# A change to a kernel

A Trainium2 kernel in raw Bass. Each change is traced through the code before it is run; then its result is given, and at the end why.

## The inputs

From the reference program:

~~~python
D_MODEL = 1024
BATCH = 1
SEQ = 256
DEPTH = 1
CHUNK = 64
Q_BLOCK = 128
DSA_HEADS = 8
DSA_HEAD_DIM = D_MODEL // DSA_HEADS
IDX_HEADS = 8
IDX_DIM = 64
IDX_TOPK_MAX = 256
GLA_HEADS = 4
GLA_DK = D_MODEL // 2 // GLA_HEADS
GLA_DV = D_MODEL // GLA_HEADS
GATE_RANK = 16
GATE_TAU = 16.0
N_EXPERTS = 32
TOP_K = 4
D_FF = D_MODEL
SWIGLU_LIMIT = 7.0
SWIGLU_ALPHA = 1.702
EXPERT_BLOCK = 128
EPS = 1e-6
IN_SIZES = (DSA_HEADS * DSA_HEAD_DIM, DSA_HEADS * DSA_HEAD_DIM, DSA_HEADS * DSA_HEAD_DIM,
            IDX_HEADS * IDX_DIM, IDX_DIM, IDX_HEADS,
            GLA_HEADS * GLA_DK, GLA_HEADS * GLA_DK, GLA_HEADS * GLA_DV, GLA_HEADS * GLA_DV,
            GATE_RANK, D_MODEL, D_MODEL)
IN_WIDTH = sum(IN_SIZES)
kernel_name = 'hybrid_dsa_gla_moe_adaln_block'
_drawn_inputs = setup_inputs
def setup_inputs(seed: int = 0) -> dict:
    key = jax.random.key(seed)
    ks = jax.random.split(key, 24)
    D = D_MODEL
    def nrm(k, shape, scale):
        return jax.random.normal(k, shape, jnp.float32) * scale
    return {
        'x': nrm(ks[0], (BATCH, SEQ, D), 1.0),
        'c': nrm(ks[1], (BATCH, D), 1.0),
        'w_ada': nrm(ks[2], (DEPTH, D, 6 * D), D ** -0.5),
        'b_ada': nrm(ks[3], (DEPTH, 6 * D), 0.02),
        'norm1_g': 1.0 + nrm(ks[4], (DEPTH, D), 0.02),
        'w_in': nrm(ks[5], (DEPTH, D, IN_WIDTH), D ** -0.5),
        'w_gate_lr': nrm(ks[6], (DEPTH, GATE_RANK, GLA_HEADS * GLA_DK), GATE_RANK ** -0.5),
        'b_gate': nrm(ks[7], (DEPTH, GLA_HEADS * GLA_DK), 0.1),
        'gla_norm_g': 1.0 + nrm(ks[8], (DEPTH, GLA_DV), 0.02),
        'w_branch_a': nrm(ks[9], (DEPTH, DSA_HEADS * DSA_HEAD_DIM, D), (DSA_HEADS * DSA_HEAD_DIM) ** -0.5),
        'w_branch_b': nrm(ks[10], (DEPTH, GLA_HEADS * GLA_DV, D), (GLA_HEADS * GLA_DV) ** -0.5),
        'w_out': nrm(ks[11], (DEPTH, D, D), D ** -0.5),
        'norm2_g': 1.0 + nrm(ks[12], (DEPTH, D), 0.02),
        'router_w': nrm(ks[13], (DEPTH, D, N_EXPERTS), D ** -0.5),
        'router_b': nrm(ks[14], (DEPTH, N_EXPERTS), 0.01),
        'w_gate_up': nrm(ks[15], (DEPTH, N_EXPERTS, D, 2 * D_FF), D ** -0.5),
        'b_gate_up': nrm(ks[16], (DEPTH, N_EXPERTS, 2 * D_FF), 0.02),
        'w_down': nrm(ks[17], (DEPTH, N_EXPERTS, D_FF, D), D_FF ** -0.5),
        'b_down': nrm(ks[18], (DEPTH, N_EXPERTS, D), 0.02),
        'final_g': 1.0 + nrm(ks[19], (D,), 0.02),
    }
def setup_inputs(seed=0):
    import zlib
    import numpy as np
    out = dict(_drawn_inputs(seed))
    spreads = {}
    factors = {'gla_norm_g': 3.889,
     'b_gate_up': 6.732,
     'b_down': 8.0,
     'final_g': 7.897,
     'router_b': 3.764}
    for name, (base, spread) in spreads.items():
        noise = np.random.default_rng([zlib.crc32(name.encode()), seed]).standard_normal(out[name].shape)
        drawn = base * np.exp(spread * noise) if base else spread * noise
        out[name] = __import__('jax').numpy.asarray(drawn.astype(out[name].dtype))
    for name, factor in factors.items():
        out[name] = (out[name] * factor).astype(out[name].dtype)
    return out
~~~

## The kernel

This version passes the check below. Parts that the changes do not touch are left out, as marked.

~~~python
import itertools
import math
from contextlib import ExitStack
import concourse.bass as bass
from concourse import mybir
F32 = mybir.dt.float32
I32 = mybir.dt.int32
BF16 = mybir.dt.bfloat16
ALU = mybir.AluOpType
ACT = mybir.ActivationFunctionType
AX = mybir.AxisListType
ds = bass.ds
P = 128
CHUNK = 64
EPS = 1e-6
IDX_DIM = 64
GATE_TAU = 16.0
TOP_K = 4
# ... lines 19 to 23 left out
PAD = -2.0e38
SLOTS = 64
PLAN = (
# ... lines 27 to 44 left out
NUMBER = {name: n for n, (name, _) in enumerate(PLAN)}
# ... lines 46 to 59 left out
def hybrid_block(nc, x, c, w_ada, b_ada, norm1_g, w_in, w_gate_lr, b_gate, gla_norm_g, w_branch_a, w_branch_b, w_out,
                 norm2_g, router_w, router_b, w_gate_up, b_gate_up, w_down, b_down, final_g, out):
    _, T, D = x.shape
    TT, KT = T // P, D // P
# ... lines 64 to 66 left out
    DV = D // GH
    NCH = T // CHUNK
    RANK = w_gate_lr.shape[1]
    E = w_gate_up.shape[1]
# ... lines 71 to 84 left out
    with ExitStack() as ctx:
        KB = 1024
        base = 16512
        def sb(name, at_kb, shape, dt=F32):
            return nc.alloc_sbuf_tensor_at(name, shape, dt, offset=base + int(at_kb * KB))
        def sem(name):
            return ctx.enter_context(nc.semaphore(name))
# ... lines 92 to 102 left out
        S = [None, sb("S1", 72, [P, GH * DV]), sb("S2", 84, [P, GH * DV]), sb("S3", 92, [P, GH * DV])]
# ... lines 104 to 112 left out
        h2 = sb("h2", 112, [P, TT, D])
# ... lines 114 to 121 left out
        yb = sb("yb", 144, [P, TT, D])
        bgu = sb("bgu", 144, [3 * E, 2 * D])
        xn = sb("xn", 152, [P, TT, D])
        rel = [sb(f"rel{i}", 152 + 2 * i, [P, 512]) for i in range(2)]
# ... lines 126 to 132 stand in the diff
        prob = [sb(f"prob{i}", 168 + 2 * i, [P, 512]) for i in range(4)]
        probT = [sb(f"probT{i}", 176 + 2 * i, [P, 512]) for i in range(4)]
        gt1 = sb("gt1", 168, [P, D])
        sc2g = sb("sc2g", 172, [P, D])
        sh2 = sb("sh2", 176, [P, D])
# ... lines 138 to 144 left out
        fgb = sb("fgb", 190, [P, D])
        ident = sb("ident", 194, [P, P])
        ones = sb("ones", 194.5, [P, P])
        before = sb("before", 195, [P, P])
# ... lines 149 to 181 left out
        rs = small("rs", [P, 8])
        rt_a = small("rt_a", [P, 8])
        rt_b = small("rt_b", [P, 8])
        lg = sb("lg", 184, [P, TT, E + TOP_K])
# ... lines 186 to 188 left out
        chosen = sb("chosen", 189, [P, TT, 3, E])
# ... lines 190 to 192 left out
        slot_id = sb("slot_id", 186.25, [P, TT, E])
        blocks = sb("blocks", 186.5, [P, E])
        blk_t = sb("blk_t", 186.75, [P, E])
# ... lines 196 to 202 stand in the diff
        cb = small("cb", [P, E])
        first_used = small("first_used", [1, 1], I32)
        table = small("table", [1, 2 * (MAXB + 1) + 2 * E + 1], I32)
# ... lines 206 to 209 left out
        place_of = small("place_of", [3 * E, E])
        key_row = sb("key_row", 187, [P, E])
        ranks = sb("ranks", 188, [P, TT, E])
        dump = sb("dump", 188.75, [3 * E, E])
        over_col = sb("over_col", 187.25, [3 * E, T // SLOTS])
        by_rank = sb("by_rank", 149.25, [E, E])
        blocks_w = sb("blocks_w", 132, [E, 3 * E])
# ... lines 217 to 219 left out
        blocks_col, key_col, rank_col, place_col, place16, first_col, first1, end_col = (
# ... lines 221 to 230 left out
        part = [sb(f"part{i}", at, [P, TT, D], BF16) for i, at in enumerate((120, 124, 190))]
        left = [sb("left0", 132, [P, D]), sb("left1", 138, [P, D])]
        slot_no = sb("slot_no", 146.5, [P, SLOTS])
        weighed = sb("weighed", 140, [P, D])
        zrow = sb("zrow", 148.25, [1, 512], BF16)
# ... lines 236 to 240 left out
        actT = sb("actT", 140, [P, 4, P])
        ysb = sb("ysb", 142, [P, 512])
        sel = sb("sel", 144, [P, TT, SLOTS])
# ... lines 244 to 251 stand in the diff
        ident16 = small("ident16", [P, P], BF16)
        selwT = sb("selwT", 145.5, [P, T])
        wT = sb("wT", 147, [P, P])
        esel = sb("esel", 148, [3 * E, SLOTS], BF16)
# ... lines 256 to 259 left out
        bank = [ctx.enter_context(nc.psum_tensor(f"bank{i}", [P, 512], F32)) for i in range(8)]
        sum_bank = [[bank[6], bank[7]], [bank[0], bank[1]]]
        gu_bank = [bank[4], bank[3]]
        x_bank, a_bank = bank[2], bank[5]
        tile_full = sem("tile_full")
        out_act = sem("out_act")
        out_dve = sem("out_dve")
# ... lines 267 to 269 left out
        g2_in, fg_in, brow_in = sem("g2_in"), sem("fg_in"), sem("brow_in")
        modq_ready = sem("modq_ready")
        pool_step, dve_step, act_step = sem("pool_step"), sem("dve_step"), sem("act_step")
        consts_ready = sem("consts_ready")
        gain1_ready = sem("gain1_ready")
        csig_ready, silc_ready, xss_ready, xvar_ready, xroot_ready, xn_ready = (
            sem(n) for n in ("csig_ready", "silc_ready", "xss_ready", "xvar_ready", "xroot_ready", "xn_ready"))
        softp_ready, gsum_ready, gexp_ready, gdiff_ready, gdec_ready, kd_ready = (
            sem(n) for n in ("softp_ready", "gsum_ready", "gexp_ready", "gdiff_ready", "gdec_ready", "kd_ready"))
        rel_used, at_masked, s_ready = sem("rel_used"), sem("at_masked"), sem("s_ready")
        nmx_ready, exp_ready, prob_ready, gsig_ready = sem("nmx_ready"), sem("exp_ready"), sem("prob_ready"), sem("gsig_ready")
        oss_ready, ovar_ready, oroot_ready, yb_ready = (sem(n) for n in ("oss_ready", "ovar_ready", "oroot_ready", "yb_ready"))
        merged_ready, x2_ready, x2ss_ready, x2var_ready, x2root_ready, h2_ready = (
            sem(n) for n in ("merged_ready", "x2_ready", "x2ss_ready", "x2var_ready", "x2root_ready", "h2_ready"))
        ranks_ready, places_ready, wt_full, wt_out = (sem(n) for n in ("ranks_ready", "places_ready", "wt_full", "wt_out"))
        rneg_ready, rexp_ready, chosen_ready, wts_ready, tables_ready = (
            sem(n) for n in ("rneg_ready", "rexp_ready", "chosen_ready", "wts_ready", "tables_ready"))
        unit_landed = [sem(f"unit_landed{n}") for n in range(6)]
        gu_in = [sem(f"gu_in{j}") for j in range(8)]
# ... lines 289 to 296 stand in the diff
        part_ready = [sem(f"part{i}_ready") for i in range(3)]
        left_ready, gate_ready, esel_ready, wpart_ready, scaled_act, scaled_dve = (
            sem(n) for n in ("left_ready", "gate_ready", "esel_ready", "wpart_ready", "scaled_act", "scaled_dve"))
        sel_ready, gath_full, gx_out, gxT_full, xg_out = (
            sem(n) for n in ("sel_ready", "gath_full", "gx_out", "gxT_full", "xg_out"))
        selw_ready, selwT_full, selw_out = sem("selw_ready"), sem("selwT_full"), sem("selw_out")
        gu_full, gcl_ready, ucl_ready, sig_ready, gs_ready, act_ready = (
            sem(n) for n in ("gu_full", "gcl_ready", "ucl_ready", "sig_ready", "gs_ready", "act_ready"))
        actT_full, actT_out, y_full, y_out, sc_full = (
            sem(n) for n in ("actT_full", "actT_out", "y_full", "y_out", "sc_full"))
        numbers_ready, zrow_ready = sem("numbers_ready"), sem("zrow_ready")
        ident16_ready, ypart_ready = sem("ident16_ready"), [sem(f"ypart{i}_ready") for i in range(3)]
        yrest_ready = [sem(f"yrest{i}_ready") for i in range(3)]
        iota_ready, add_done, last_full = sem("iota_ready"), sem("add_done"), sem("last_full")
# ... lines 311 to 317 stand in the diff
            if name.startswith("sum"):
                eng.wait_ge(modq_ready, int(name[3:]) + 1)
            else:
                wait_tile(eng, name)
        def wait_out(eng, name):
            eng.wait_ge(out_act if TAKER[name] == "A" else out_dve, OUT_COUNT[name])
        class Steps:
# ... lines 325 to 331 left out
            def settle(self):
                self.eng.wait_ge(*self.last)
        block = ctx.enter_context(nc.Block())
        @block.sync
        def _(sp):
            def load_expert_piece(e, j):
                if j < 8:
                    w = w_gate_up[0, e, (j // 2) * 2 * P:(j // 2 + 1) * 2 * P, :].rearrange("(p r) n -> p r n", r=2)
                    sp.dma_start(gu_slot[j][:], w[:, j % 2, :]).then_inc(gu_in[j], 16)
                else:
                    i = j - 8
                    w = w_down[0, e, (i // 2) * 4 * P:(i // 2 + 1) * 4 * P, :].rearrange("(p r) n -> p r n", r=4)
                    sp.dma_start(dn_slot[i][:], w[:, 2 * (i % 2):2 * (i % 2) + 2, :]).then_inc(dn_in[i], 16)
            def land(e, n):
                w, rows, r = ((w_gate_up, slice(n * 2 * P, (n + 1) * 2 * P), 2) if n < 4 else
                              (w_down, slice((n - 4) * 4 * P, (n - 3) * 4 * P), 4))
                src = w[0, e, rows, :] if isinstance(e, int) else w[0, ds(e, 1), rows, :].rearrange("a p n -> (a p) n")
                sp.dma_start(landing[n % 3][:].rearrange("p a n -> p (a n)"),
                             src.rearrange("(p r) n -> p (r n)", r=r)).then_inc(unit_landed[n], 16)
            for n, (kind, i, last) in enumerate(PIECES):
                if n >= NP2:
                    wait_read(sp, PIECES[n - NP2][2])
                sp.dma_start(piece[n % NP2][:], piece_source(kind, i)).then_inc(piece_in[n % NP2], 16)
                if n == 3:
                    sp.dma_start(wsm[:, :, 0:96], columns(w_in, col["ki"], 96)).then_inc(wsm_in, 16)
                    sp.dma_start(wsm[:, :, 96:P], columns(w_in, col["lr"], 32)).then_inc(wsm_in, 16)
                if n == 4:
                    for i in range(2):
                        sp.dma_start(wgl[64 * i:64 * i + RANK, :], w_gate_lr[0, :, 2 * i * P:2 * (i + 1) * P]).then_inc(wgl_in, 16)
                if n == 7:
# ... lines 362 to 368 stand in the diff
            for q in (3, 0, 1, 2):
# ... lines 370 to 379 stand in the diff
                return sp.value_load(table_x[0:1, place:place + 1] if isinstance(place, int) else table_x[0:1, ds(place, 1)], min_val=0, max_val=E - 1)
            sp.wait_ge(gath_full, 1)
            sp.wait_ge(left_ready, TT)
            land(E - 1, 2)
            for n in range(3, 6):
                sp.wait_ge(second_unit_in_place[n - 3], 32)
                land(E - 1, n)
            sp.wait_ge(tables_ready, 1)
            def land_first_half(place):
                expert = expert_at(sp.snap(place + 1))
                for n in range(3):
                    sp.wait_ge(second_unit_in_place[n + 3], 16 * place + 16)
# ... lines 392 to 413 left out
            for t, q in ((0, 0), (1, 0), (1, 1)):
                cols_ = slice(512 * q, 512 * q + 512)
# ... lines 416 to 419 left out
        def _(pool):
# ... lines 421 to 445 left out
                                             pattern=[[0, 2 * GH], [1, CHUNK]], channel_multiplier=-1), at_masked)
            wait_tile(pool, "ya3")
            pool.dma_start(sc2g[:], norm2_g[0:1, :].to_broadcast([P, D])).then_inc(g2_in, 16)
# ... lines 449 to 456 stand in the diff
            for i in range(4):
                q = i // 2
                pool.dma_start(bd[E * i:E * (i + 1), :], b_down[0, :, 512 * q:512 * q + 512]).then_inc(bd_in, 16)
            wait_out(pool, "ab3")
            pool.dma_start(shift_store[:], sh2[0:1, :]).then_inc(shift_out, 16)
            pool.wait_ge(shift_out, 16)
            pool.dma_start(shc[:], shift_store[0].rearrange("(k p) -> p k", p=P), allow_slow_non_contiguous=True).then_inc(shc_in, 16)
# ... lines 464 to 495 left out
            step.settle()
            step(nc.gpsimd.tensor_tensor(bd[:], bd[:], gt2q[:], ALU.mult), gate_ready)
# ... lines 498 to 503 stand in the diff
            for i in range(2):
                step.settle()
                step(nc.gpsimd.tensor_tensor(wrest[:], wrest[:] if i else wts[:], wparts[:, i, :, :], ALU.subtract))
                step.settle()
# ... lines 508 to 515 left out
            pool.wait_ge(first_count_ready, 1)
# ... lines 517 to 522 left out
        def _(act):
# ... lines 524 to 587 left out
            step(A(decay[:].rearrange("p h n -> p (h n)"), gsum[:].rearrange("p h n -> p (h n)"), ACT.Exp,
                   scale=1.0 / GATE_TAU), gdec_ready)
# ... lines 590 to 615 left out
            def take_ya(i):
                t, half = divmod(i, 2)
# ... lines 618 to 647 left out
            def take_T(dst, kind, i):
                t, half = divmod(i, 2)
                take(f"{kind}{i}", (dst[:, 4 * half:4 * half + 4, t * P:(t + 1) * P],
                                    tile(f"{kind}{i}")[:].rearrange("p (h q) -> p h q", h=4), ACT.Copy, {}))
# ... lines 652 to 666 left out
            def norm_root(t):
                act.wait_ge(x2var_ready, t + 1)
                step(A(root[:, t:t + 1], sqe[:, t:t + 1], ACT.Sqrt), x2root_ready)
            def take_partial(t):
                take(f"rp{t}", (rpart[:, t * P:(t + 1) * P], tile(f"rp{t}")[:, 0:P], ACT.Copy, {}))
            def round_part(i, t):
# ... lines 673 to 679 stand in the diff
            norm_root(0)
            round_part(0, 0)
# ... lines 682 to 694 stand in the diff
                step(A(eexp[:, t, :], lg[:, t, 0:E], ACT.Exp, bias=nr8[:, t:t + 1]), rexp_ready)
            round_part(0, 1)
            act.wait_ge(gath_full, 1)
            step(A(gx[:], x_bank[:], ACT.Copy), gx_out)
# ... lines 699 to 702 left out
            A(wT[:], x_bank[:, 0:P], ACT.Copy).then_inc(wt_out, 1)
            act.wait_ge(tables_ready, 1)
            act.wait_ge(part_ready[2], TT)
            nb = act.value_load(table_n, min_val=E, max_val=MAXB)
            def act_block(g1_, g2_):
                act.wait_ge(gu_full, g1_)
                A(sig[:], gu_bank[0][:], ACT.Sigmoid, scale=ALPHA).then_inc(sig_ready, 1)
# ... lines 710 to 737 left out
            for q in range(2):
                cols_ = slice(512 * q, 512 * q + 512)
# ... lines 740 to 743 left out
        def _(dve):
            V = nc.vector
            step = Steps(dve, dve_step)
            def chain(ins, signal=None):
                step(ins, signal)
                step.settle()
            def inverse_root(n, count, seen, var_ready, root_ready, first=0, done=None):
                c_ = slice(first, first + n)
                dve.wait_ge(*seen)
                chain(V.tensor_scalar(sqe[:, c_], sq[:, c_], 1.0 / count, EPS, ALU.mult, ALU.add), var_ready)
                dve.wait_ge(root_ready, 1 if n > 1 else first + 1)
                chain(V.reciprocal(rt_a[:, c_], root[:, c_]))
                chain(V.tensor_tensor(rt_b[:, c_], rt_a[:, c_], rt_a[:, c_], ALU.mult))
                chain(V.tensor_tensor(rt_b[:, c_], rt_b[:, c_], sqe[:, c_], ALU.mult))
                chain(V.tensor_scalar(rt_b[:, c_], rt_b[:, c_], -0.5, 1.5, ALU.mult, ALU.add))
                chain(V.tensor_tensor(rs[:, c_], rt_a[:, c_], rt_b[:, c_], ALU.mult), done)
# ... lines 760 to 770 left out
            def take_xT(i):
                t, half = divmod(i, 2)
# ... lines 773 to 831 left out
            def state(*numbers):
                for half, n in itertools.product(range(2), numbers):
# ... lines 834 to 837 left out
                    for j in range(2):
                        h = 2 * half + j
                        src = tile(name)[:, j * DV:(j + 1) * DV]
                        dst = S[n][:, h * DV:(h + 1) * DV]
# ... lines 842 to 850 left out
            def logits(g):
                if g < 2:
                    n, w, t = 4, P, 0
                else:
                    n, w, t = 2, T, 1
                if g >= 4:
                    wait_tile(dve, f"pt{g - 4}")
                wait_tile(dve, f"lg{g}")
                L = prob[g % 4][:].rearrange("p (h s) -> p h s", h=n)
                chain(V.scalar_tensor_tensor(L, tile(f"lg{g}")[:].rearrange("p (h s) -> p h s", h=n), float(P) ** -0.5,
                                             keep[t][:].unsqueeze(1).to_broadcast([P, n, w]), ALU.mult, ALU.add), out_dve)
                chain(V.tensor_reduce(mx[:, 4 * g:4 * g + n], L, AX.X, ALU.max))
                chain(V.tensor_scalar(nmx[:, 4 * g:4 * g + n], mx[:, 4 * g:4 * g + n], -1.0, None, ALU.mult), nmx_ready)
# ... lines 864 to 870 left out
            def gate(i):
                cc, t = divmod(i, TT)
                dst = yb[:, t, 512 * cc:512 * cc + 512]
                dve.wait_ge(gsig_ready, i + 1)
                chain(V.tensor_tensor(dst, tile(f"gb{i}")[:], dst, ALU.mult), out_dve)
                dst = dst.rearrange("p (h v) -> p h v", h=2)
# ... lines 877 to 895 left out
            for i in range(4):
                t, half = divmod(i, 2)
                for j in range(2):
                    h = 2 * half + j
                    dst = yb[:, t, h * DV:(h + 1) * DV]
# ... lines 901 to 905 left out
            def take_sum(r):
                cols_ = slice(512 * (r % 2), 512 * (r % 2) + 512)
                dst = (gt1, sh2, sc2g)[r // 2][:, cols_]
# ... lines 909 to 922 left out
            def take_wb(i):
                m = mergedT[:, 2 * i:2 * i + 2, :].rearrange("p a b -> p (a b)")
                wait_tile(dve, f"wb{i}")
# ... lines 926 to 928 left out
            def take_wo(i):
# ... lines 930 to 932 left out
                chain(V.tensor_tensor(tmp[:], tile(f"wo{i}")[:], gt1[:, 512 * cc:512 * cc + 512], ALU.mult), out_dve)
                chain(V.tensor_tensor(x2[t][cc][:], xv, tmp[:], ALU.add), x2_ready)
                cols_ = slice(512 * cc, 512 * cc + 512)
                step(V.tensor_tensor(h2[:, t, cols_] if t else u0[:, cols_], x2[t][cc][:], sc2g[:, cols_], ALU.mult), u_ready)
# ... lines 937 to 948 stand in the diff
                dve.wait_ge(piece_in[n % NP2], 16 * (n // NP2 + 1))
                if r >= 2:
                    wait_tile(dve, f"ab{r - 2}")
# ... lines 952 to 989 left out
            take_gate()
            dve.wait_ge(row_full, 1)
# ... lines 992 to 998 stand in the diff
                    step(V.tensor_tensor(part[2][:, t, :], left[t][:], part[1][:, t, :], ALU.subtract), part_ready[2])
                else:
                    chain(V.tensor_tensor(left[t][:], h2[:, t, :], part[0][:, t, :], ALU.subtract), left_ready)
# ... lines 1002 to 1007 left out
            step(V.memset(zrow[:], 0.0), zrow_ready)
            subtract_part(1, 0)
# ... lines 1010 to 1020 stand in the diff
                chain(V.match_replace(lgw[:, t, :], r8[:, t, :], lg[:, t, :], GONE))
                step(V.tensor_scalar(chosen[:, t, :, :], lgw[:, t:t + 1, 0:E].to_broadcast([P, 3, E]), GONE, None, ALU.is_equal),
                     chosen_ready)
            def router_weights(t):
                dve.wait_ge(rexp_ready, t + 1)
                step.settle()
                chain(V.scalar_tensor_tensor(wts[:, t, :], eexp[:, t, :], 1.0, chosen[:, t, 0, :], ALU.mult, ALU.mult,
                                             accum_out=rt_a[:, t:t + 1]))
# ... lines 1029 to 1043 stand in the diff
            step(V.tensor_tensor(over[:], counts.unsqueeze(2).to_broadcast([P, E, T // SLOTS]),
# ... lines 1045 to 1050 stand in the diff
            step(V.tensor_scalar(blocks_w[:], ones[0:E, 0:3 * E], blocks_col[0:E, :], None, ALU.mult))
            chain(V.scalar_tensor_tensor(dump[:], key_row[0:3 * E, :], key_col[:], ones[0:3 * E, 0:E], ALU.is_gt, ALU.mult,
                                         accum_out=rank_col[:]))
            step(V.tensor_scalar(by_rank[:], iota[0:E, 0:E], rank_col[0:E, :], None, ALU.is_equal), ranks_ready)
# ... lines 1055 to 1068 stand in the diff
            step(V.tensor_scalar(first_w[:], ones[0:E, :], first_col[0:E, :], None, ALU.mult))
# ... lines 1070 to 1095 stand in the diff
                dve.wait_ge(gu_full, g1_)
                V.tensor_scalar(gu_bank[1][:], gu_bank[1][:], LIMIT + 1.0, 1.0 - LIMIT, ALU.min, ALU.max).then_inc(ucl_ready, 1)
                dve.wait_ge(sig_ready, g1_)
                V.scalar_tensor_tensor(gcl[:], gu_bank[0][:], LIMIT, sig[:], ALU.min, ALU.mult).then_inc(gs_ready, 1)
                dve.wait_ge(gs_ready, g1_)
                dve.wait_ge(ucl_ready, g1_)
                V.scalar_tensor_tensor(act_t[:], gcl[:], GATE_MOST, gu_bank[1][:], ALU.min, ALU.mult).then_inc(act_ready, 1)
            def scale_y(into, after, signal):
                dve.wait_ge(y_full, after)
                dve.wait_ge(selw_out, after)
                V.scalar_tensor_tensor(into[:], a_bank[:], slot_w[:], gt2q[:], ALU.mult, ALU.mult).then_inc(signal, 1)
            with dve.Fori(0, dve.snap(nb - 1)) as g:
                g1_ = dve.snap(g + 1)
                e = dve.value_load(table_e[0:1, ds(g + 1, 1)], min_val=0, max_val=E - 1)
                dve.wait_ge(gath_full, g1_)
                dve.wait_ge(selw_ready, g1_)
                V.tensor_scalar(slot_no[:], slot_no[:], float(SLOTS), None, ALU.add).then_inc(iota_ready, 1)
                dve.wait_ge(iota_ready, g1_)
                select(e)
# ... lines 1115 to 1121 stand in the diff
                    V.tensor_tensor(a_bank[:], a_bank[:], ypart[i][:], ALU.subtract).then_inc(yrest_ready[i + 1], 1)
            activation(nb)
            scale_y(ysb, dve.snap(nb + 1), y_out)
            dve.wait_ge(gu_in[0], 16 * E)
            for t in range(TT):
                dve.wait_ge(last_full, t + 1)
                for q in range(2):
                    cols_ = slice(512 * q, 512 * q + 512)
# ... lines 1130 to 1132 left out
            for q in range(2):
                cols_ = slice(512 * q, 512 * q + 512)
# ... lines 1135 to 1138 left out
            for q in range(2):
                cols_ = slice(512 * q, 512 * q + 512)
# ... lines 1141 to 1143 left out
        def _(pe):
            M = nc.tensor.matmul
            filled = [0]
            def keep_busy(into, n):
                for _ in range(n):
                    M(into[:], bias3[:, 0:P], bias3[:, 0:512], start=True, stop=True)
            def begin(name):
                assert PLAN[filled[0]][0] == name, (PLAN[filled[0]][0], name)
                if filled[0] >= 8:
                    wait_out(pe, PLAN[filled[0] - 8][0])
                filled[0] += 1
                return tile(name)
            def full(ins):
                ins.then_inc(tile_full, 1)
# ... lines 1158 to 1208 left out
            for i in range(4):
                t, half = divmod(i, 2)
# ... lines 1211 to 1359 left out
            for i in range(4):
                t, half = divmod(i, 2)
# ... lines 1362 to 1394 left out
            for i in range(4):
                t, half = divmod(i, 2)
# ... lines 1397 to 1427 left out
            pe.wait_ge(row_out, 1)
            transposes("hh0", u0, None, 0)
            transposes("hh1", u0, None, 1)
            pe.wait_ge(u_ready, 4)
            transposes("hh3", h2, 1, 1)
            for t in range(TT):
                ps = begin(f"rp{t}")
                for r in range(2):
                    wait_out(pe, f"hh{2 * t + r}")
                    for q in range(4):
                        k = 4 * r + q
                        ins = M(ps[32 * q:32 * q + 32, 0:P], wr[:, k, :], h2T[:, k, t * P:(t + 1) * P], start=(r == 0), stop=(r == 1))
                full(ins)
# ... lines 1441 to 1462 stand in the diff
                            start=(t == 0), stop=(t == TT - 1))
                return ins
            def gather_transposes(into):
                for j in range(4):
# ... lines 1467 to 1488 stand in the diff
                for (a, b), which, rows in zip(zip(ends, ends[1:]), (expert_no, place16, expert_no, first1, blocks_col),
                                               (of_block, of_block, by_place, by_place, ones)):
                    M(ps[0:1, a:b], which[0:E, :], rows[0:E, 0:b - a], start=True, stop=True)
                full(M(ps[:, 256:256 + E], first_w[:], ident[0:E, 0:E], start=True, stop=True))
            def weight_transposes():
                pe.wait_ge(wts_ready, TT)
                nc.tensor.transpose(x_bank[:, 0:P], wts4[:].rearrange("p q t e -> p (q t e)"), ident[:]).then_inc(wt_full, 1)
# ... lines 1496 to 1506 left out
            def bias_rows():
                for i in range(4):
# ... lines 1509 to 1515 stand in the diff
                for k in range(KT):
                    pe.wait_ge(gu_in[k], landed)
                    for u in range(2):
                        for q in range(2):
                            cols_ = slice(1024 * u + 512 * q, 1024 * u + 512 * q + 512)
                            ins = M(gu_bank[u][64 * q:64 * q + 64, :], xg[:, k % 4, 64 * (k // 4):64 * (k // 4) + 64],
                                    gu_slot[k][:, cols_], start=(k == 0), stop=(k == KT - 1))
                    ins.then_inc(gu_used[k] if k < KT - 1 else gu_full, 1)
                    if k == 0:
                        for u in range(2):
# ... lines 1526 to 1532 stand in the diff
                sources = [(t, i) for t in range(TT) for i in range(3)]
                for t, i in sources:
                    for q in range(2):
# ... lines 1536 to 1540 left out
            def down(landed, g1_, g2_):
                pe.wait_ge(ypart_ready[2], g1_)
# ... lines 1543 to 1545 left out
                pe.wait_ge(gs_ready, g1_)
# ... lines 1547 to 1553 left out
                pe.wait_ge(act_ready, g1_)
# ... lines 1555 to 1561 left out
                pe.wait_ge(actT_out, g1_)
                for f in range(KT):
                    if f % 2 == 0:
                        pe.wait_ge(dn_in[f // 2], landed)
                    for q in range(2):
                        ins = M(a_bank[64 * q:64 * q + 64, :], actT[:, f % 4, 64 * (f // 4):64 * (f // 4) + 64],
# ... lines 1568 to 1577 stand in the diff
                pe.wait_ge(part_ready[i], TT)
            wait_out(pe, "te")
            wait_out(pe, "rt")
            pe.wait_ge(wt_out, 1)
            pe.wait_ge(gate_ready, 1)
            with pe.Fori(0, pe.snap(nb - 1)) as g:
                g1_ = pe.snap(g + 1)
                g2_ = pe.snap(g + 2)
                landed = pe.value_load(table_w[0:1, ds(g, 1)], min_val=16, max_val=16 * E)
# ... lines 1587 to 1611 left out
~~~

## The check

Each version is built for the chip and then run in the instruction-level simulator with its race detector on. The run must end, and the outputs must be finite and agree with the reference within bounds. A version can fail by a data race, a semaphore race, a deadlock, NaN or inf, wrong values, a read of memory that it has not written, or a refusal by the build. The simulator fills memory that was never written with NaN and refuses most reads of bytes that still belong to an earlier tile.

## Change 1, to the kernel above

~~~diff
--- before.py
+++ after.py
@@ -126,7 +126,7 @@
         ojunk = sb("ojunk", 166, [P, DV])
         yaT = sb("yaT", 152, [P, H, T])
         ybT = sb("ybT", 160, [P, KT, T])
-        h2T = sb("h2T", 160, [P, KT, T])
+        h2T = sb("h2T", 88, [P, KT, T])
         wgl = sb("wgl", 160, [P, 2 * P])
         wsm = sb("wsm", 162, [P, KT, P])
         lrT = sb("lrT", 167, [P, T])
@@ -196,7 +196,7 @@
         first_slot = small("first_slot", [P, TT])
         steps8 = small("steps8", [P, T // SLOTS])
         over = sb("over", 188.25, [P, E, T // SLOTS])
-        rpart = sb("rpart", 152, [P, T])
+        rpart = sb("rpart", 98, [P, T])
         u0 = sb("u0", 128, [P, D])
         shc = small("shc", [P, KT])
         rb2 = small("rb2", [1, E])
@@ -244,8 +244,8 @@
         chosen2 = sb("chosen2", 144.5, [P, TT, 2, SLOTS], BF16)
         selT = sb("selT", 145, [P, T], BF16)
         ypart = [sb(f"ypart{i}", at, [P, 512], BF16) for i, at in enumerate((142, 143, 145.5))]
-        wpart = sb("wpart", 187, [P, E, TT * 3], BF16)
-        wrest = sb("wrest", 186.5, [P, TT, E])
+        wpart = sb("wpart", 99, [P, E, TT * 3], BF16)
+        wrest = sb("wrest", 99.5, [P, TT, E])
         wtcol = small("wtcol", [P, TT * 3], BF16)
         slot_w = small("slot_w", [P, 1])
         slot_w3 = small("slot_w3", [P, 3])
@@ -289,8 +289,8 @@
         dn_in = [sem(f"dn_in{j}") for j in range(4)]
         bgu_in, bd_in = sem("bgu_in"), sem("bd_in")
         first_count_ready = sem("first_count_ready")
-        u_ready, row_full, row_out, rank0_full, rank1_full, sel0_ready, shift_out, shc_in = (
-            sem(n) for n in ("u_ready", "row_full", "row_out", "rank0_full", "rank1_full", "sel0_ready", "shift_out", "shc_in"))
+        u_ready, row_full, row_out, rank0_full, rank1_full, sel0_ready, shift_out, shc_in, rs1_ready, scaled_ready, added_ready = (
+            sem(n) for n in ("u_ready", "row_full", "row_out", "rank0_full", "rank1_full", "sel0_ready", "shift_out", "shc_in", "rs1_ready", "scaled_ready", "added_ready"))
         gu_used = [sem(f"gu_used{j}") for j in range(8)]
         dn_used = [sem(f"dn_used{j}") for j in range(3)]
         bias3_ready = sem("bias3_ready")
@@ -311,7 +311,7 @@
         fss_ready, fvar_ready, froot_ready, rs_ready, stored = (
             sem(n) for n in ("fss_ready", "fvar_ready", "froot_ready", "rs_ready", "stored"))
         def tile(name):
-            return bank[NUMBER[name] % 8]
+            return bank[5 if name in ("rt", "br") else NUMBER[name] % 8]
         def wait_tile(eng, name):
             eng.wait_ge(tile_full, NUMBER[name] + 1)
         def wait_read(eng, name):
@@ -362,7 +362,7 @@
                     sp.dma_start(gng[:], gla_norm_g[0:1, :].to_broadcast([P, DV])).then_inc(late_in, 16)
                     sp.dma_start(wr[:], router_w[0].rearrange("(k p) n -> p k n", p=P)).then_inc(late_in, 16)
                     sp.dma_start(rb[:], router_b[0:1, :]).then_inc(late_in, 16)
-                if kind in ("wa", "wb"):
+                if kind in ("wa", "wb") and (kind, i) != ("wb", 1):
                     wait_tile(sp, "o3")
                     load_expert_piece(0, 8 + 2 * (kind == "wb") + i)
             last_users = [[last for n, (_, _, last) in enumerate(PIECES) if n % NP2 == q][-1] for q in range(NP2)]
@@ -370,10 +370,14 @@
                 wait_read(sp, last_users[q])
                 load_expert_piece(0, 2 * q)
                 load_expert_piece(0, 2 * q + 1)
+                if q == 3:
+                    wait_tile(sp, "wb3")
+                    land(E - 1, 0)
             second_unit_in_place = [gu_in[1], gu_in[3], gu_in[5], gu_in[7], dn_in[1], dn_in[3]]
-            wait_tile(sp, "rl1")
-            land(E - 1, 0)
-            sp.wait_ge(h2_ready, 4)
+            wait_tile(sp, "rp1")
+            load_expert_piece(0, 11)
+            sp.wait_ge(h2_ready, 2)
+            sp.wait_ge(added_ready, 2)
             sp.wait_ge(gate_ready, 1)
             land(E - 1, 1)
             def expert_at(place):
@@ -449,8 +453,8 @@
             for q in range(2):
                 a = 5 * D + 512 * q
                 pool.dma_start(gt2b[64 * q:64 * q + 64, :], b_ada[0:1, a:a + 512].to_broadcast([64, 512])).then_inc(brow_in, 16)
-            for part, dst in ((2, gt1), (3, sh2), (4, fgb)):
-                pool.dma_start(dst[:], b_ada[0:1, part * D:(part + 1) * D].to_broadcast([P, D])).then_inc(brow_in, 16)
+            for n, dst in ((2, gt1), (3, sh2), (4, fgb)):
+                pool.dma_start(dst[:], b_ada[0:1, n * D:(n + 1) * D].to_broadcast([P, D])).then_inc(brow_in, 16)
             wait_tile(pool, "yT3")
             for i in range(3):
                 pool.dma_start(bgu[E * i:E * (i + 1), :], b_gate_up[0]).then_inc(bgu_in, 16)
@@ -498,6 +502,13 @@
             wait_tile(pool, "wo3")
             for i in range(2):
                 step(nc.gpsimd.memset(ypart[i][:], 0.0), ypart_ready[i])
+            for half in range(2):
+                cols_ = slice(512 * half, 512 * half + 512)
+                pool.wait_ge(scaled_ready, half + 1)
+                nc.gpsimd.tensor_tensor(h2[:, 1, cols_], h2[:, 1, cols_], sh2[:, cols_], ALU.add).then_inc(added_ready, 1)
+            pool.wait_ge(added_ready, 2)
+            pool.wait_ge(part_ready[0], TT)
+            nc.gpsimd.tensor_tensor(left[1][:], h2[:, 1, :], part[0][:, 1, :], ALU.subtract).then_inc(left_ready, 1)
             pool.wait_ge(wts_ready, TT)
             wparts = wpart[:].rearrange("p e (t i) -> p i t e", i=3)
             step(nc.gpsimd.tensor_copy(wparts[:, 0, :, :], wts[:]))
@@ -673,7 +684,7 @@
                 if i:
                     act.wait_ge(left_ready, t + 1)
                 else:
-                    act.wait_ge(h2_ready, 2 * t + 2)
+                    act.wait_ge(added_ready if t else h2_ready, 2)
                 step(A(part[i][:, t, :], left[t][:] if i else h2[:, t, :], ACT.Copy), part_ready[i])
             square_sum(0, 0)
             square_sum(0, 1)
@@ -682,13 +693,17 @@
             square_sum(1, 0)
             round_part(1, 0)
             take_T(h2T, "hh", 2)
+            take_T(h2T, "hh", 0)
             square_sum(1, 1)
-            take_T(h2T, "hh", 0)
+            take_T(h2T, "hh", 1)
             norm_root(1)
-            take_T(h2T, "hh", 1)
             take_T(h2T, "hh", 3)
             take_partial(0)
             take_partial(1)
+            act.wait_ge(rs1_ready, 1)
+            for half in range(2):
+                cols_ = slice(512 * half, 512 * half + 512)
+                A(h2[:, 1, cols_], h2[:, 1, cols_], ACT.Copy, scale=rs[:, 1:2]).then_inc(scaled_ready, 1)
             step(A(warm[:, 1:2], ident[:, 0:1], ACT.Exp))
             for t in range(TT):
                 act.wait_ge(rneg_ready, t + 1)
@@ -937,12 +952,12 @@
             def norm_scale(t):
                 dve.wait_ge(x2ss_ready, 2 * t + 2)
                 chain(V.tensor_tensor(sq[:, t:t + 1], sq[:, t:t + 1], sq[:, TT + t:TT + t + 1], ALU.add))
-                inverse_root(1, D, (x2ss_ready, 2 * t + 2), x2var_ready, x2root_ready, first=t)
-            def norm_rows(t):
+                inverse_root(1, D, (x2ss_ready, 2 * t + 2), x2var_ready, x2root_ready, first=t,
+                             done=rs1_ready if t else None)
+            def first_rows():
                 for half in range(2):
                     cols_ = slice(512 * half, 512 * half + 512)
-                    step(V.scalar_tensor_tensor(h2[:, t, cols_], h2[:, t, cols_] if t else u0[:, cols_], rs[:, t:t + 1],
-                                                sh2[:, cols_], ALU.mult, ALU.add), h2_ready)
+                    step(V.scalar_tensor_tensor(h2[:, 0, cols_], u0[:, cols_], rs[:, 0:1], sh2[:, cols_], ALU.mult, ALU.add), h2_ready)
             def weigh(r):
                 n = PIECE_NO["ada", 4 + r]
                 w, dst = piece[n % NP2], modq[r % 2]
@@ -992,7 +1007,7 @@
             step(V.tensor_copy(cb[:], tile("hc")[:, 64:64 + E]), row_out)
             step.settle()
             norm_scale(0)
-            norm_rows(0)
+            first_rows()
             def subtract_part(i, t):
                 dve.wait_ge(part_ready[i], t + 1)
                 if i:
@@ -1010,11 +1025,12 @@
             dve.wait_ge(numbers_ready, 1)
             step(V.tensor_scalar(esel[:], ones[0:3 * E, 0:SLOTS], expert_no[:], None, ALU.is_gt), esel_ready)
             take_wo(3)
+            step(V.memset(lg[:, :, E:E + TOP_K], PAD))
             norm_scale(1)
-            step(V.memset(lg[:, :, E:E + TOP_K], PAD))
-            for t in range(TT):
+            def logits(t):
                 wait_tile(dve, f"rl{t}")
                 chain(V.scalar_tensor_tensor(lg[:, t, 0:E], tile(f"rl{t}")[:, 0:E], rs[:, t:t + 1], cb[:], ALU.mult, ALU.add), out_dve)
+            def four_largest(t):
                 chain(V.max(r8[:, t, :], lg[:, t, 0:E]))
                 step(V.tensor_scalar(nr8[:, t:t + 1], r8[:, t, 0:1], -1.0, None, ALU.mult), rneg_ready)
                 chain(V.memset(r8[:, t, TOP_K:8], PAD))
@@ -1029,15 +1045,26 @@
                 chain(V.reciprocal(rt_b[:, t:t + 1], rt_a[:, t:t + 1]))
                 chain(V.tensor_scalar(wts[:, t, :], wts[:, t, :], rt_b[:, t:t + 1], None, ALU.mult))
                 step(V.tensor_copy(wts4[:, :, t, :], wts[:, t, :].unsqueeze(1).to_broadcast([P, 2, E])), wts_ready)
+            def chosen_of_slots(*slots):
+                for t, slot in enumerate(slots):
+                    V.tensor_scalar(chosen2[:, t, :, :], slot_no[:].unsqueeze(1).to_broadcast([P, 2, SLOTS]), slot, None, ALU.is_equal)
             def first_slots(t, ranks_):
                 chain(V.scalar_tensor_tensor(first_slot[:, t:t + 1], ranks_, 1.0, chosen[:, t, 0, 0:1], ALU.add, ALU.mult))
                 V.tensor_scalar(sel[:, t, :], slot_no[:], first_slot[:, t:t + 1], None, ALU.is_equal).then_inc(
                     sel_ready if t else sel0_ready, 1)
-            dve.wait_ge(rank0_full, 1)
-            first_slots(0, bank[6][:, 0:1])
-            norm_rows(1)
-            dve.wait_ge(rank1_full, 1)
-            first_slots(1, bank[5][:, 0:1])
+            def choose_slots(t, rank_full, ranks_):
+                dve.wait_ge(rank_full, 1)
+                step.settle()
+                first_slots(t, ranks_)
+            logits(0)
+            four_largest(0)
+            logits(1)
+            choose_slots(0, rank0_full, bank[4][:, 0:1])
+            four_largest(1)
+            choose_slots(1, rank1_full, bank[3][:, 0:1])
+            router_weights(0)
+            router_weights(1)
+            chosen_of_slots(first_slot[:, 0:1], first_slot[:, 1:2])
             wait_tile(dve, "rt")
             counts, counts_col = tile("rt")[:, TT * E:TT * E + E], tile("rt")[0:3 * E, (TT + 1) * E:(TT + 1) * E + 1]
             chain(V.tensor_tensor(over_col[:], counts_col.to_broadcast([3 * E, T // SLOTS]), steps8[0:3 * E, :], ALU.is_gt))
@@ -1045,6 +1072,7 @@
                                  steps8[:].unsqueeze(1).to_broadcast([P, E, T // SLOTS]), ALU.is_gt))
             chain(V.tensor_reduce(blocks_col[:], over_col[:], AX.X, ALU.add))
             chain(V.tensor_reduce(blocks[:], over[:], AX.X, ALU.add))
+            step(V.tensor_scalar(first_used[:], blocks[0:1, 0:1], 1.0, None, ALU.add), first_count_ready)
             step(V.scalar_tensor_tensor(key_col[:], blocks_col[:], sorts_col[:], expert_no[:], ALU.mult, ALU.subtract))
             chain(V.tensor_tensor(key_row[:], blocks[:], sorts_row[:], ALU.mult))
             chain(V.tensor_tensor(key_row[:], key_row[:], iota[:, 0:E], ALU.subtract))
@@ -1055,14 +1083,12 @@
             chain(V.scalar_tensor_tensor(dump[:], iota[0:3 * E, 0:E], rank_col[:], place_of[:], ALU.is_equal, ALU.mult,
                                          accum_out=place_col[:]))
             step(V.tensor_scalar(by_place[:], iota[0:E, 0:E], place_col[0:E, :], None, ALU.is_equal))
-            step(V.tensor_scalar(first_used[:], blocks[0:1, 0:1], 1.0, None, ALU.add), first_count_ready)
             chain(V.tensor_scalar(place16[:], place_col[:], 16.0, 16.0, ALU.mult, ALU.add))
             step(V.tensor_copy(ranks[:].rearrange("p t e -> p (t e)"), tile("rt")[:, 0:TT * E]), out_dve)
+            subtract_part(1, 1)
             wait_tile(dve, "br")
-            chain(V.scalar_tensor_tensor(dump[:], place_of[:], place_col[:], tile("br")[0:3 * E, 0:E], ALU.is_lt, ALU.mult,
+            chain(V.scalar_tensor_tensor(dump[:], place_of[:], place_col[:], tile("br")[0:3 * E, 4 * E:5 * E], ALU.is_lt, ALU.mult,
                                          accum_out=first_col[:]), out_dve)
-            router_weights(0)
-            router_weights(1)
             step(V.tensor_scalar(started[:], iota[0:3 * E, 0:MAXB + 1], first_col[:], None, ALU.is_ge))
             chain(V.tensor_tensor(end_col[:], first_col[:], blocks_col[:], ALU.add))
             step(V.tensor_scalar(first1[:], first_col[:], 1.0, None, ALU.add))
@@ -1070,26 +1096,20 @@
             step.settle()
             step(V.scalar_tensor_tensor(of_block[:], iota[0:3 * E, 0:MAXB + 1], end_col[:], started[:], ALU.is_lt, ALU.mult),
                  places_ready)
-            subtract_part(0, 1)
             def select(e):
                 for t in range(TT):
                     ins = V.tensor_scalar(pick[:, t, :], slot_no[:], slot_id[:, t, ds(e, 1)], None, ALU.is_equal)
                 ins.then_inc(sel_ready, 1)
-            def select_weights(e):
-                for t in range(TT):
-                    slot = first_slot[:, t:t + 1] if e is None else slot_id[:, t, ds(e, 1)]
-                    V.tensor_scalar(chosen2[:, t, :, :], slot_no[:].unsqueeze(1).to_broadcast([P, 2, SLOTS]), slot, None, ALU.is_equal)
-                one = (wpart[:, 0:1, :] if e is None else wpart[:, ds(e, 1), :]).rearrange("p a b -> p (a b)")
-                V.tensor_copy(wtcol[:], one).then_inc(selw_ready, 1)
+            def weight_of_slots(one):
+                V.tensor_copy(wtcol[:], one.rearrange("p a b -> p (a b)")).then_inc(selw_ready, 1)
             wait_tile(dve, "te")
             chain(V.tensor_copy(table[:], tile("te")[0:1, 0:ends[5]]), tables_ready)
-            subtract_part(1, 1)
             for t in range(TT):
                 chain(V.scalar_tensor_tensor(slot_id[:, t, :], tile("te")[:, 256:256 + E], float(SLOTS), ranks[:, t, :],
                                              ALU.mult, ALU.add), out_dve if t == 1 else None)
                 chain(V.scalar_tensor_tensor(slot_id[:, t, :], slot_id[:, t, :], 1.0, chosen[:, t, 0, :], ALU.add, ALU.mult))
             dve.wait_ge(wpart_ready, 1)
-            select_weights(None)
+            weight_of_slots(wpart[:, 0:1, :])
             dve.wait_ge(gate_ready, 1)
             nb = dve.value_load(table_n, min_val=E, max_val=MAXB)
             def activation(g1_):
@@ -1115,7 +1135,8 @@
                 activation(g1_)
                 dve.wait_ge(selwT_full, g1_)
                 V.tensor_scalar(esel[:], ones[0:3 * E, 0:SLOTS], of_block[:, ds(g + 1, 1)], None, ALU.mult).then_inc(esel_ready, 1)
-                select_weights(e)
+                chosen_of_slots(*(slot_id[:, t, ds(e, 1)] for t in range(TT)))
+                weight_of_slots(wpart[:, ds(e, 1), :])
                 scale_y(a_bank, dve.snap(g + 2), yrest_ready[0])
                 for i in range(2):
                     dve.wait_ge(ypart_ready[i], dve.snap(g + 2))
@@ -1441,22 +1462,6 @@
                 ps = begin(f"rl{t}")
                 wait_out(pe, f"rp{t}")
                 full(M(ps[:, 0:E], rpart[:, t * P:(t + 1) * P], stack[:], start=True, stop=True))
-            ps = begin("rt")
-            keep_busy(ps, 3)
-            pe.wait_ge(chosen_ready, 1)
-            M(bank[6][:, 0:E], before[:], chosen[:, 0, 0, :], start=True, stop=True).then_inc(rank0_full, 1)
-            keep_busy(ps, 2)
-            pe.wait_ge(chosen_ready, 2)
-            M(bank[5][:, 0:E], before[:], chosen[:, 1, 0, :], start=True, stop=False)
-            M(bank[5][:, 0:E], ones[:], chosen[:, 0, 0, :], start=False, stop=True).then_inc(rank1_full, 1)
-            M(ps[:, 0:E], before[:], chosen[:, 0, 0, :], start=True, stop=True)
-            M(ps[:, E:3 * E], ones[:], chosen[:, 0, 0:2, :], start=True, stop=False)
-            M(ps[:, E:2 * E], before[:], chosen[:, 1, 0, :], start=False, stop=False)
-            M(ps[:, 2 * E:3 * E], ones[:], chosen[:, 1, 0, :], start=False, stop=True)
-            for t in range(TT):
-                ins = M(ps[0:3 * E, 3 * E:3 * E + 1], chosen[:, t, :, :].rearrange("p c e -> p (c e)"), ones[:, 0:1],
-                        start=(t == 0), stop=(t == TT - 1))
-            full(ins)
             def gather(into, t):
                 for q in range(2):
                     ins = M(into[64 * q:64 * q + 64, :], sel[:, t, :], h2[:, t, 512 * q:512 * q + 512],
@@ -1467,22 +1472,43 @@
                     ins = nc.tensor.transpose(into[:, j * P:(j + 1) * P],
                                               gx[:].rearrange("p (m i r) -> p m r i", m=2, r=2)[:, j // 2, j % 2, :], ident[:])
                 ins.then_inc(gxT_full, 1)
+            def zero_sums(t, q):
+                M(sum_bank[t][q][:], zrow[0:1, 0:P], zrow[:], start=True, stop=False)
+            pe.wait_ge(zrow_ready, 1)
+            zero_sums(0, 0)
+            zero_sums(0, 1)
+            zero_sums(1, 1)
+            pe.wait_ge(chosen_ready, 1)
+            M(bank[4][:, 0:E], before[:], chosen[:, 0, 0, :], start=True, stop=True).then_inc(rank0_full, 1)
+            wait_out(pe, "rl0")
+            zero_sums(1, 0)
+            M(bank[3][:, 0:E], ones[:], chosen[:, 0, 0, :], start=True, stop=False)
             wait_out(pe, "rl1")
+            pe.wait_ge(h2_ready, 2)
             pe.wait_ge(sel0_ready, 1)
             gather(x_bank, 0)
-            keep_busy(bank[7], 2)
+            pe.wait_ge(chosen_ready, 2)
+            M(bank[3][:, 0:E], before[:], chosen[:, 1, 0, :], start=False, stop=True).then_inc(rank1_full, 1)
+            ps = begin("rt")
+            wait_out(pe, "hh1")
+            M(ps[:, 0:E], before[:], chosen[:, 0, 0, :], start=True, stop=True)
+            M(ps[:, E:3 * E], ones[:], chosen[:, 0, 0:2, :], start=True, stop=False)
+            pe.wait_ge(added_ready, 2)
             pe.wait_ge(sel_ready, 1)
-            pe.wait_ge(h2_ready, 4)
             gather(x_bank, 1).then_inc(gath_full, 1)
-            pe.wait_ge(zrow_ready, 1)
+            M(ps[:, E:2 * E], before[:], chosen[:, 1, 0, :], start=False, stop=False)
+            M(ps[:, 2 * E:3 * E], ones[:], chosen[:, 1, 0, :], start=False, stop=True)
             for t in range(TT):
-                for q in range(2):
-                    M(sum_bank[t][q][:], zrow[0:1, 0:P], zrow[:], start=True, stop=False)
-            ps = begin("br")
-            pe.wait_ge(ranks_ready, 1)
-            full(M(ps[0:3 * E, 0:E], blocks_w[:], by_rank[:], start=True, stop=True))
+                ins = M(ps[0:3 * E, 3 * E:3 * E + 1], chosen[:, t, :, :].rearrange("p c e -> p (c e)"), ones[:, 0:1],
+                        start=(t == 0), stop=(t == TT - 1))
+            full(ins)
             pe.wait_ge(gx_out, 1)
             gather_transposes(x_bank)
+            def rank_blocks():
+                ps = begin("br")
+                pe.wait_ge(ranks_ready, 1)
+                full(M(ps[0:3 * E, 4 * E:5 * E], blocks_w[:], by_rank[:], start=True, stop=True))
+                weight_transposes()
             def block_tables():
                 ps = begin("te")
                 pe.wait_ge(places_ready, 1)
@@ -1509,7 +1535,7 @@
                     q, t = divmod(i, 2)
                     M(sum_bank[t][q][:], wT[E * i:E * (i + 1), :], bd[E * i:E * (i + 1), :], start=False, stop=False,
                       tile_position=(E * i, 0))
-            def gate_up(landed, g1_, beside=()):
+            def gate_up(landed, g1_, beside={}):
                 pe.wait_ge(xg_out, g1_)
                 pe.wait_ge(esel_ready, g1_)
                 pe.wait_ge(selw_out, g1_)
@@ -1526,7 +1552,7 @@
                             for q in range(2):
                                 cols_ = slice(1024 * u + 512 * q, 1024 * u + 512 * q + 512)
                                 M(gu_bank[u][64 * q:64 * q + 64, :], esel[:], bias3[:, cols_], start=False, stop=False)
-                    if k < len(beside):
+                    if k in beside:
                         beside[k]()
             def next_rows(g2_):
                 pe.wait_ge(sel_ready, g2_)
@@ -1568,10 +1594,9 @@
                                 dn_slot[f // 2][:, f % 2, 512 * q:512 * q + 512], start=(f == 0), stop=(f == KT - 1))
                     if f % 2 == 1:
                         ins.then_inc(dn_used[f // 2] if f < KT - 1 else y_full, 1)
-            keep_busy(a_bank, 3)
-            wait_out(pe, "br")
+            keep_busy(gu_bank[0], 3)
             pe.wait_ge(ident16_ready, 1)
-            gate_up(16, 1, (block_tables, weight_transposes))
+            gate_up(16, 1, {0: rank_blocks, 2: block_tables})
             pe.wait_ge(tables_ready, 1)
             nb = pe.value_load(table_n, min_val=E, max_val=MAXB)
             for i in range(3):
~~~

### Trace

1. Hunks in order.
- `h2T` 160→88 KiB (8 KiB, 88–96); `rpart` 152→98 (98–99); `wpart` 187→99, `wrest` 186.5→99.5.
- New semaphores `rs1_ready`, `scaled_ready`, `added_ready`; `tile("rt")` and `tile("br")` become `bank[5]`.
- SP: the ("wb",1) piece load moves behind "rp1"; `land(E - 1, 0)` moves behind "wb3"; `h2_ready` 4→2 plus `added_ready` 2.
- Pool: loop variable `part`→`n`; new add on `h2[:, 1]`, new subtract into `left[1]`.
- ACT: waits, order, new in-place scale of `h2[:, 1]`.
- DVE: `first_rows`, new `logits`, `four_largest`, `choose_slots` on banks 4 and 3, `chosen_of_slots`, moved `first_used`, `router_weights`, `subtract_part(1, 1)`; `subtract_part(0, 1)` removed.
- PE: `zero_sums`, ranks, "rt", gather reordered; "br" writes columns 128:160 from inside `gate_up`; `keep_busy` into `gu_bank[0]`; `wait_out(pe, "br")` removed.

2. Name `part`. The old loop made `part` local to the Pool function. After the rename, `part[0][:, 1, :]` resolves to the list of tiles. The second `def logits(t)` rebinds the name after the earlier calls. Both close.

3. `h2[:, 1]` chain. DVE writes u into it (`u_ready`). PE reads it in "hh2", "hh3". ACT takes hh2 and hh3 before the scale, so the PE reads have finished. ACT waits `rs1_ready` 1, set by the last chain of `inverse_root(first=1)`, which follows `take_wo(3)`. Scale gives `scaled_ready` 1, 2; Pool adds `sh2` per half, `added_ready` 1, 2. Readers: `round_part(0, 1)`, `gather(x_bank, 1)` and the Pool subtract all wait `added_ready` 2. `h2_ready` now reaches 2 only, and every printed wait asks for 2.

4. `left_ready`: two incrementers. DVE gives 1 (t=0), Pool gives 2. Can Pool's come first? Pool waits `part_ready[0]` 2, set by `round_part(0, 1)`. ACT issues that after `round_part(1, 0)`, which waited `left_ready` 1. That wait is met by DVE alone. `left[1]` is 138–142 KiB; `bd` and `gt2q` addresses are left out.

5. Landing. `land(E - 1, 0)` now waits only "wb3". The address of `landing[0]` is left out. The four tiles leaving 152–168 and 186.5–187.4, and `dn_slot[3]` loading after "rp1", fit a re-plan, but the slot addresses are not printed. `h2T` at 88–96 overlaps S2 (84–88)? No; it overlaps S3 (92–96), whose last readers are in "o3", far ahead of "hh". `wpart` is 32·6·2 = 384 bytes, ending before 99.5.

6. Bank numbers. `zero_sums(1, 0)` (bank 0) follows `wait_out "rl0"`, and `x_bank` (bank 2) follows `wait_out "rl1"`. In the old order rt, br, te follow rl1. If rl0 is bank 0, rl1 is bank 1, yet `zero_sums(1, 1)` writes bank 1 with no wait, straight after the rl1 matmul, while DVE has yet to read rl1. So that numbering would destroy rl1. Test against the old code: "rt" used `NUMBER % 8` alongside banks 6, 5, 7 and 2, and `gather(x_bank, 0)` needed only `wait_out "rl1"`. That reads as rl1 in bank 2. The new `begin("rt")` adds `wait_out "hh1"` for bank 5.

7. Resolving it. PE order: hh2, then hh0, hh1, hh3, rp0, rp1, rl0, rl1. With hh1 in bank 5: hh0=4, hh1=5, hh3=6, rp0=7, rp1=0, rl0=1, rl1=2. This agrees with rl1 in bank 2, and old rt=3, br=4, te=5 agrees with old `keep_busy(bank[7])` and ranks in 6 and 5. Two independent lines give the same numbering, so step 6's first numbering is wrong: rl0 is bank 1.

8. Consequence for `zero_sums`. `sum_bank = [[bank[6], bank[7]], [bank[0], bank[1]]]`, indexed `sum_bank[t][q]`. `zero_sums(1, 1)` is bank 1, the bank of rl0; `zero_sums(1, 0)` is bank 0, rp1, already released by `wait_out "rp1"` before rl1. The code issues `zero_sums(1, 1)` after only `pe.wait_ge(zrow_ready, 1)`, and places `wait_out(pe, "rl0")` before `zero_sums(1, 0)`. `zrow_ready` is set before `take_wo(3)`, long before. So a `start=True` matmul writes zeros over all of bank 1, [128, 512], including `tile("rl0")[:, 0:E]`, while DVE `logits(0)` reads it after only `tile_full`. Nothing orders the two. The Trainium skill, PSUM page, states that two engines on one bank and quadrant collide.

9. Checking the numbering again, since the finding rests on it. Alternative: rl0=0, rl1 would have to be not 1. PLAN is left out; an entry between rl0 and rl1 is impossible, as the printed loop begins them consecutively and `begin` asserts PLAN order, unless the rl loop (its head is at unprinted line 1461, `for t`) holds nothing else; the body printed is three lines. So rl1 = rl0+1 mod 8. Case rl0=0: rl1=1, overwritten by the unguarded `zero_sums(1, 1)`, since `wait_out "rl1"` comes later. Case rl0=1: step 8. Any safe numbering must keep rl0 and rl1 out of 6, 7, 1 and rl1 out of 0, 3, 4: rl0=4 gives rl1=5, but bank 4 is written before `wait_out "rl0"`, though after `chosen_ready` 1, which follows `logits(0)`; then rl1=5 is guarded before "rt". Against it: hh1 would be bank 0, and in the old code `M(bank[5]...)` waited `chosen_ready` 2, safe; old rt=6 would clash with old rank0 in bank 6, where `keep_busy(ps, 2)` overwrites it unordered. Excluded. rl0=2, rl1=3 has `M(bank[3]...)` before `wait_out "rl1"`, also a race. rl0=3, rl1=4 is hit by rank0. rl0=5 gives rl1=6, zeroed. Every remaining numbering has an unordered write.

10. "te" bank. Under step 7, te is NUMBER%8 = 5 as well, shared with rt and br. `block_tables` waits `places_ready`, which DVE sets after its reads of rt and br with `step.settle()`. "br" writes bank 5 after `ranks_ready`, but DVE then reads `tile("rt")[:, 0:TT * E]` (the `ranks` copy) after signalling `ranks_ready`: PE writes columns 128:160 of bank 5 while DVE reads columns 0:64. PE reaches it after `xg_out`; no printed wait orders it with that copy. A second possible bank conflict, later.

11. Banks 4 and 3. `keep_busy(gu_bank[0], 3)` follows `sel0_ready`, after DVE read bank 4; bank 3 is rewritten after `sel_ready` 1. Deadlock check: DVE `choose_slots(1)` needs `rank1_full`, which needs `sel0_ready` and rl1 out, both earlier on DVE; `rneg_ready` 2 feeds ACT, then `round_part(0, 1)`; no cycle appears. `weight_transposes` writes `x_bank` after `xg_out` 1.

12. Weighing. The first fault met is the zeroing matmul on bank 1 against DVE's read of the router logits tile, unordered on every schedule under the consistent numberings; the race detector should report it before wrong routing shows. The bank 5 overlap comes second. The numbering is inferred, PLAN being left out, which leaves some room. Forecast: a data race.

Verdict before the run: it fails with a data race (chance of passing: 10 in 100).

### Result

The version failed with a data race.

~~~text
PsumBankConflict: PSUM bank conflict (core 0): DVE READ(bank5) and the earlier PE WRITE(bank5) both use PSUM bank 5, partitions 0-31, and nothing orders them: the earlier instruction is PE instruction #941 and engine DVE is only synchronized with PE instructions through #925.
Prior Instruction I-3099 :  PE Matmult wait:S[ranks_ready]>=1 out=[dt.float32@bank5_set+128:[[512, 96], [1, 32]]] in=[dt.float32@by_rank_193_set:[[32, 32], [1, 32]], dt.float32@blocks_w_194_set:[[96, 32], [1, 96]]] start_tensor_calc=True stop_tensor_calc=True tile_size=(32, 128) tile_position=(0, 0)  update:S[tile_full]++1
Current Instruction I-1794 : DVE TensorCopy wait:S[dve_step]>=210 out=[dt.float32@ranks_190_set:[[64, 128], [1, 64]]] in=[dt.float32@bank5_set:[[512, 128], [1, 64]]]  update:S[out_dve]++1
~~~

## Trying a fix

Step 10 found this: I-3099 is the "br" matmul from `rank_blocks`, released by `ranks_ready`, and I-1794 is the later DVE copy into `ranks` from bank 5. A repair can hold "br" until that copy's `out_dve`; `wait_out(pe, "rt")` does so and leaves DVE's order alone.

~~~diff
--- before.py
+++ after.py
@@ -1507,4 +1507,5 @@
             def rank_blocks():
                 ps = begin("br")
+                wait_out(pe, "rt")
                 pe.wait_ge(ranks_ready, 1)
                 full(M(ps[0:3 * E, 4 * E:5 * E], blocks_w[:], by_rank[:], start=True, stop=True))
~~~

The `ranks` copy is DVE's last read of "rt" and precedes its wait for "br", so the new wait orders the banks without a cycle. "te" follows `places_ready`, after both tiles are read. The printed line numbers put "rl0" in the same loop as "rp0", which likely makes bank 1 the already released "rp1", so `zero_sums(1, 1)` looks safe. The main risk is a hidden reuse of SBUF around the landing slots. Chance of passing: 82 in 100.

The patched version passed the check.

The pass confirms that ordering the "br" matmul after the `ranks` copy removes the conflict, and that the wait brings no deadlock; the patched version was not run on a chip. It cures the fault. Given up is the overlap of PE's `gate_up` work behind `rank_blocks` with DVE's steps from `ranks_ready` to the copy. Having the copy finish before the `ranks_ready` increment is another place to mend. The forecast's bank numbers and landing risk rest on left-out lines.

## Why change 1 failed

The Trainium skill, PSUM page, gives the rule: two engines may not use one bank and quadrant at once, even at disjoint columns, so a guard has to go by bank and quadrant and not by address. Before the change "rt" and "br" took consecutive `NUMBER[name] % 8` banks, which protected the same copy.

On a chip an overlap would raise `PSUM_COLLISION` and could corrupt `ranks`, by that page; not run.

The trace in hindsight. The forecast of a data race came true, but from a wrong leading cause. Step 10 had the real pair and ranked it second.

The `begin(f"rl{t}")` lines continue the `rp{t}` loop: rp0, rl0, rp1, rl1.
- Step 6, "rl0 is bank 0, rl1 is bank 1": rl1 is then bank 2.
- Step 7, "rp1=0, rl0=1": from hh1=5, rp0=7, rl0=0, rp1=1, rl1=2.
- Step 8, "bank 1, the bank of rl0": it is rp1's, released by `wait_out(pe, f"rp{t}")`; bank 0 is rl0's, not rp1's as that step says, and `wait_out(pe, "rl0")` guards it.
- Step 9, "rl1 = rl0+1 mod 8": +2, since "rp1" is begun between them. The rl lines have no loop head "at unprinted line 1461"; their head is the printed `for t` above `begin(f"rp{t}")`. So "Every remaining numbering has an unordered write" fails too: rl0=0, rl1=2 has both tiles guarded by their `wait_out`.
- Step 12, "unordered on every schedule": bank 1 holds no router logits tile, and the zeroing of bank 0, which does, follows `wait_out(pe, "rl0")`.

The patched version keeps those `zero_sums` lines and passes. Absolute banks are inferred, PLAN being left out; step 5's landing addresses are also unprinted.

To carry over. When a change maps two PSUM tiles onto one bank and they share a 32-partition quadrant, list every read of the first tile and check that each precedes an increment that the second tile's matmul waits on; disjoint columns do not help. When banks follow tile order, take that order from the loop nesting, indentation included.
